# A change to a kernel

A Trainium2 kernel in Tile. Each change is traced through the code before it is run; then its result is given, and at the end why.

## The inputs

From the reference program:

~~~python
D_MODEL = 1024
BATCH = 1
SEQ = 256
DEPTH = 2
ATTN_HEADS = 16
HEAD_DIM = 64
ATTN_WIDTH = ATTN_HEADS * HEAD_DIM
IDX_HEADS = 8
IDX_DIM = 64
IDX_SCALE = (IDX_HEADS ** -0.5) * (IDX_DIM ** -0.5)
TOPK_MAX = 256
Q_BLOCK = 128
ROPE_THETA = 10000.0
D_INNER = 2 * D_MODEL
SSM_HEAD_DIM = 64
SSM_HEADS = D_INNER // SSM_HEAD_DIM
SSM_GROUPS = 4
HEADS_PER_GROUP = SSM_HEADS // SSM_GROUPS
D_STATE = 128
SSM_CONV = 4
SSM_CHUNK = 256
XBC_WIDTH = D_INNER + 2 * SSM_GROUPS * D_STATE
D_FF = 2816
FFN_CONV = 3
EPS = 1e-6
SPLITS = (ATTN_WIDTH, ATTN_WIDTH, ATTN_WIDTH, IDX_HEADS * IDX_DIM, IDX_DIM, IDX_HEADS,
          D_INNER, XBC_WIDTH, SSM_HEADS, D_MODEL, D_MODEL)
IN_WIDTH = sum(SPLITS)
SPLIT_POINTS = tuple(int(v) for v in np.cumsum(SPLITS)[:-1])
DEPTH_2 = 1
N_HEADS = D_MODEL // HEAD_DIM
N_MOBA = N_HEADS // 4
N_FOX = (N_HEADS - N_MOBA) // 2
N_DIL = N_HEADS - N_MOBA - N_FOX
N_ALIBI = N_MOBA + N_DIL
MOBA_BLOCK = 256
MOBA_TOPK = 3
MOBA_QCHUNK = 32
def setup_inputs(seed=0):
    out = dict(first_inputs(seed))
    for name, value in second_inputs(seed + 1).items():
        if name != "x":
            out[name + "_2"] = value
    return out
def setup_inputs(seed=0):
    import zlib
    import numpy as np
    out = dict(_drawn_inputs(seed))
    spreads = {}
    factors = {'q_norm_g': 7.449,
     'k_norm_g': 7.283,
     'ssm_conv_b': 8.0,
     'd_skip': 3.242,
     'ffn_conv_b': 8.0,
     'attn_norm_2': 2.978,
     'q_gain_2': 6.313,
     'k_gain_2': 6.254,
     'out_gain_2': 4.468,
     'mlp_norm_2': 3.542}
    for name, (base, spread) in spreads.items():
        noise = np.random.default_rng([zlib.crc32(name.encode()), seed]).standard_normal(out[name].shape)
        drawn = base * np.exp(spread * noise) if base else spread * noise
        out[name] = __import__('jax').numpy.asarray(drawn.astype(out[name].dtype))
    for name, factor in factors.items():
        out[name] = (out[name] * factor).astype(out[name].dtype)
    return out
~~~

## The kernel

This version passes the check below. Parts that the changes do not touch are left out, as marked.

~~~python
from contextlib import ExitStack
import numpy as np
import concourse.bass as bass
import concourse.tile as tile
from concourse import mybir
from concourse._compat import with_exitstack
F32 = mybir.dt.float32
F32R = mybir.dt.float32r
I32 = mybir.dt.int32
AF = mybir.ActivationFunctionType
OP = mybir.AluOpType
AX = mybir.AxisListType
P = 128
T = 256
TS = T + 2
D = 1024
KD = 8
HEADS = 16
HD = 64
IDX_HEADS = 8
# ... lines 21 to 27 left out
NEG = -1e30
# ... lines 29 to 42 left out
def block_stack(ctx: ExitStack, tc: tile.TileContext, A, out, dbg=None):
    nc = tc.nc
    pool = ctx.enter_context(tc.tile_pool(name="sb", bufs=1))
    psum = ctx.enter_context(tc.tile_pool(name="ps", bufs=1, space=bass.MemoryType.PSUM))
    def sb(shape, tag, dtype=F32, bufs=1):
        return pool.tile(list(shape), dtype, tag=tag, name=tag, bufs=bufs)
# ... lines 49 to 51 left out
    def ps_acc():
        wide["n"] += 1
        return ps_sd() if wide["on"] and wide["n"] % 2 else ps_mm()
    def ps_sd():
        return psum.tile([P, 512], F32, tag="sd", name="sd", bufs=4)
    V, S, G, TE = nc.vector, nc.scalar, nc.gpsimd, nc.tensor
    def show(name, ap):
        if dbg is not None and name in dbg:
            nc.gpsimd.dma_start(dbg[name], ap)
    def bc(ap, shape):
        return ap.broadcast_to(list(shape))
    kc = sb([P, 704], "kc")
    nc.sync.dma_start(kc, A["consts"])
    ident = kc[:, 0:128]
    tri_ones = kc[:, 128:384]
    cneg = kc[:, 384:640]
    ones = kc[:, 256:384]
    inv_freq = kc[:, 640:672]
    onehot = kc[0:64, 672:704]
# ... lines 71 to 87 stand in the diff
        y = sb([P, n], f"rsq{n}", F32, 5 if n > 2 else 2)
        G.tensor_tensor(y, v, nhalf[:, 0:n], op=OP.pow)
        return y
    def log1p_exp(u, shape, tag):
        a = sb(shape, tag + "a")
# ... lines 93 to 95 left out
        S.activation(a, a, AF.Exp, scale=-1.0)
        V.tensor_scalar(z, a, 2.0, None, op0=OP.add)
        V.reciprocal(z, z)
        V.tensor_tensor(z, a, z, op=OP.mult)
        V.tensor_tensor(a, z, z, op=OP.mult)
# ... lines 101 to 103 left out
        V.scalar_tensor_tensor(q, q, 1.0, z, op0=OP.add, op1=OP.mult)
# ... lines 105 to 125 left out
        V.tensor_scalar(half, ang, 0.5, None, op0=OP.mult)
        V.tensor_tensor(x2, half, half, op=OP.mult)
# ... lines 128 to 135 left out
        V.scalar_tensor_tensor(ps_, ps_, 1.0, half, op0=OP.add, op1=OP.mult)
# ... lines 137 to 141 left out
        V.scalar_tensor_tensor(sin, pc_, 1.0, ps_, op0=OP.add, op1=OP.mult)
        V.tensor_scalar(sin, sin, 2.0, None, op0=OP.mult)
        V.tensor_tensor(cos, ps_, ps_, op=OP.mult)
# ... lines 145 to 167 left out
    S.activation(ctmp, cact, AF.Tanh, scale=0.5)
    V.scalar_tensor_tensor(cact, ctmp, 1.0, cact, op0=OP.add, op1=OP.mult)
    class Stream:
        def __init__(self, ap):
            self.ap, self.at = ap, 0
# ... lines 173 to 185 left out
        V.tensor_tensor(lo, src, hi.bitcast(F32), op=OP.subtract)
    def cm(ws, n_tiles, kt_n, xh, xl, evac):
        total, at = n_tiles * kt_n, 0
        acc = None
        while at < total:
            nb = min(16, total - at)
            raw = ws.load(nb * 128)
            for h0 in range(0, nb, 8):
                hb = min(8, nb - h0)
                wh, wl = split(raw[:, h0 * 128:(h0 + hb) * 128], hb * 128)
                for b in range(hb):
                    n, k = divmod(at, kt_n)
                    if k == 0:
                        acc = ps_acc()[:, 0:T]
                    w = slice(b * 128, b * 128 + 128)
                    TE.matmul(acc, wh[:, w], xh(k), start=k == 0, stop=False)
                    TE.matmul(acc, wh[:, w], xl(k), start=False, stop=False)
                    TE.matmul(acc, wl[:, w], xh(k), start=False, stop=k == kt_n - 1)
                    if k == kt_n - 1:
                        evac(n, acc)
                    at += 1
                yield
    def tm(ws, width, xh, xl, evac):
        raw = ws.load(8 * width)
        acc = ps_mm()[:, 0:2 * width].rearrange("p (t n) -> p t n", t=2)
# ... lines 211 to 223 left out
    def first(ws, items, xh, xl, evacs):
        total = sum(i[1] for i in items)
        per = min(KD, 2048 // total)
        part = max(1, 1024 // total)
        acc = [ps_acc() for _ in items]
        for k0 in range(0, KD, per):
            raw = ws.load(per * total)
            for k1 in range(0, per, part):
                m = min(part, per - k1)
                wh, wl = split(raw[:, k1 * total:(k1 + m) * total], m * total)
                for j in range(m):
                    k = k0 + k1 + j
                    o = j * total
                    for a, it in zip(acc, items):
                        w = slice(o, o + it[1])
                        o += it[1]
                        if it[0] == "c":
# ... lines 241 to 243 left out
                            TE.matmul(a[0:it[1], c], wl[:, w], xh(k)[:, c], start=False, stop=k == KD - 1)
                            continue
                        for t in range(2):
# ... lines 247 to 250 left out
                            TE.matmul(b, xh(k)[:, tk], wl[:, w], start=False, stop=k == KD - 1 and t == 1)
                yield
        for a, it, ev in zip(acc, items, evacs):
            ev(a[0:it[1]] if it[0] == "c" else a[:, 0:2 * it[1]].rearrange("p (t n) -> p t n", t=2))
    def weave(dense, side):
# ... lines 256 to 258 left out
        for g, _ in dense:
            for _ in g:
                done += 1
                while at < len(side) and at * n < done * len(side):
                    side[at]()
                    at += 1
                background()
# ... lines 266 to 271 stand in the diff
            n += 1
            background()
            while items and items[0][0] <= n:
                items.pop(0)[1]()
        for i in items:
            i[1]()
# ... lines 278 to 282 left out
    def defer(steps, f):
        later.append([steps, f])
    def background():
        for d in later:
            d[0] -= 1
        while later and later[0][0] <= 0:
            later.pop(0)[1]()
        tick["n"] += 1
        if ada_work and tick["n"] >= tick["per"]:
            tick["n"] -= tick["per"]
            ada_work.pop(0)()
# ... lines 294 to 298 left out
    def ada_steps(l, tags=None):
        ws = Stream(A[f"ada{l}"])
        mod, gain = mods[l], gains[l]
        def step(i):
            def f():
                raw = sb([P, 2, 1024], tags[i], bufs=1) if tags else sb([P, 2, 1024], "raw", bufs=RAW)
                nc.sync.dma_start(raw.rearrange("p a b -> p (a b)"), ws.ap[:, i * 2048:(i + 1) * 2048])
                for j in range(2):
                    n = i + 8 * j if i < 8 else 2 * i + j
                    V.scalar_tensor_tensor(raw[:, j], raw[:, j], 0.5, cact, op0=OP.mult, op1=OP.mult,
                                           accum_out=mod[:, n:n + 1])
                if i < 8:
                    m, b_ = [x.rearrange("p (a b) -> p a b", b=8)[:, :, i] for x in (mod[:, 0:16], par[l][:, 0:16])]
                    V.tensor_tensor(m, m, b_, op=OP.add)
                    V.scalar_tensor_tensor(gain[:, i:i + 1], mod[:, 8 + i:9 + i], 1.0, pcol(l, "norm1_g")[:, i:i + 1],
                                           op0=OP.add, op1=OP.mult)
                    return
                s = slice(2 * i, 2 * i + 2)
                V.tensor_tensor(mod[:, s], mod[:, s], par[l][:, s], op=OP.add)
                if 16 <= i < 20:
                    c = 2 * i - 32
                    V.scalar_tensor_tensor(gain[:, 8 + c:10 + c], mod[:, s], 1.0, pcol(l, "norm2_g")[:, c:c + 2],
                                           op0=OP.add, op1=OP.mult)
# ... lines 322 to 329 stand in the diff
            S.activation(sq, x, AF.Square)
            if self.seen == 1:
                self.acc = sq
            elif self.seen < self.n:
# ... lines 334 to 355 stand in the diff
        def __init__(self):
            self.h = sb([P, KD, T], "H0", F32R)
            self.l = sb([P, KD, T], "H1", F32R)
        def add(self, k, rows, gain, shift):
            a = sb([P, T], "t1k", bufs=9)
            V.scalar_tensor_tensor(a, xT[:, k], gain[:, k:k + 1], rows, op0=OP.mult, op1=OP.mult)
            if shift is None:
                split_act(a, self.h[:, k], self.l[:, k])
                return
            S.activation(self.h[:, k], a, AF.Identity, bias=shift[:, k:k + 1])
            V.scalar_tensor_tensor(self.l[:, k], a, shift[:, k:k + 1], self.h[:, k].bitcast(F32),
                                   op0=OP.add, op1=OP.subtract)
        def all(self, rows, gain, shift):
            for k in range(KD):
                self.add(k, rows, gain, shift)
        def parts(self):
            return (lambda k: self.h[:, k]), (lambda k: self.l[:, k])
    class Scaled(Normed):
        def __init__(self, tags):
            self.h = sb([P, KD, TS], tags[0], F32R)
            self.l = sb([P, KD, TS], tags[1], F32R)
        def add(self, k, gain, shift):
            h, l = self.h[:, k], self.l[:, k]
            S.activation(h[:, 0:T], xT[:, k], AF.Copy, scale=gain[:, k:k + 1])
            V.scalar_tensor_tensor(l[:, 0:T], xT[:, k], gain[:, k:k + 1], h[:, 0:T].bitcast(F32),
                                   op0=OP.mult, op1=OP.subtract)
            if shift is not None:
# ... lines 383 to 392 stand in the diff
                S.activation(u, u, AF.Identity, bias=b)
            ev(n, u)
        return f
    def transpose_heads(src, dst, n_pairs):
        def f():
            pt = ps_sd()
            for j in range(n_pairs):
                for t in range(2):
                    TE.transpose(pt[:, j * T + t * P: j * T + (t + 1) * P], src[:, t, j * P:(j + 1) * P], ident)
            for j in range(n_pairs):
                S.copy(dst(j), pt[:, j * T:(j + 1) * T])
        defer(3, f)
    def rope(acc, nh, ct, st, res):
# ... lines 406 to 408 left out
        t2 = sb([P, 2, 256], "rp2", bufs=2)[:, :, 0:w].rearrange("p t (h d) -> p t h d", d=HD)
        def tab(x, lo, hi):
            return bc(x[:, :, lo:hi].unsqueeze(2), [P, 2, nh, hi - lo])
        V.tensor_tensor(t1, a4, tab(ct, 0, 64), op=OP.mult)
# ... lines 413 to 415 left out
    def head_rstd(acc, nh, tok=None):
        w = nh * HD
        sq = sb([P, 2, 256], "rp2", bufs=2)[:, :, 0:w]
        if tok is None:
            S.activation(sq, acc, AF.Square)
        else:
            for t in range(2):
                S.activation(sq[:, t], acc[:, t], AF.Square, scale=tok[:, t:t + 1])
        v = sb([P, 2 * nh], "hv", bufs=2)
        V.tensor_reduce(v, sq.rearrange("p t (h d) -> p (t h) d", d=HD), AX.X, OP.add)
        V.tensor_scalar(v, v, 1.0 / HD, EPS, op0=OP.mult, op1=OP.add)
        y = rsqrt(v, 2 * nh)
        if tok is not None:
            V.tensor_tensor(y.rearrange("p (t h) -> p t h", t=2), y.rearrange("p (t h) -> p t h", t=2),
                            bc(tok.unsqueeze(2), [P, 2, nh]), op=OP.mult)
        return y
    def by_head(dst, src, r, nh):
        V.tensor_tensor(dst.rearrange("p t (h d) -> p t h d", d=HD),
                        src.rearrange("p t (h d) -> p t h d", d=HD),
                        bc(r.rearrange("p (t h) -> p t h", t=2).unsqueeze(3), [P, 2, nh, HD]), op=OP.mult)
    def softmax_steps(p, qt, kt, v, logits, o_evac):
        st = {}
        def scores():
            pr = sb([P, 2, 384], "P0", bufs=2)
            nm = sb([P, 4], "nm", bufs=3)
            sm = sb([P, 4], "smx", bufs=3)
            for j in range(2):
                sc = ps_sd()
# ... lines 444 to 457 left out
        def turned():
# ... lines 459 to 461 left out
            pb = ps_sd()
            for j in range(2):
                TE.transpose(pa[:, j * P:(j + 1) * P], pr[:, j, 0:P], ident)
            for i in range(2):
                for j in range(2):
                    TE.transpose(pb[:, (i * 2 + j) * P:(i * 2 + j + 1) * P],
                                 pr[:, j, P + i * P:2 * P + i * P], ident)
            S.copy(pts[:, 0].rearrange("p j n -> p (j n)"), pa[:, 0:T])
            S.copy(pts[:, 1:3].rearrange("p i j n -> p (i j n)"), pb)
            st["pts"] = pts
        def values():
            pts = st["pts"]
            po = ps_sd()
            for j in range(2):
                h = 2 * p + j
                rows_ = slice(j * HD, (j + 1) * HD)
                hc = slice(h * HD, (h + 1) * HD)
                TE.matmul(po[rows_, 0:P], v[:, 0, hc], pts[:, 0, j], start=True, stop=True)
                TE.matmul(po[rows_, P:T], v[:, 0, hc], pts[:, 1, j], start=True, stop=False)
                TE.matmul(po[rows_, P:T], v[:, 1, hc], pts[:, 2, j], start=False, stop=True)
            o_evac(p, po[:, 0:T])
        return [scores, turned, values]
    def lo_tiles(n, tags):
        big = [sb([P, KD, T], g_, F32R) for g_ in tags]
# ... lines 486 to 488 left out
    def first_layer(l, norm, scaled):
        ws = Stream(A[f"w{l}"])
        mod, gain = mods[l], gains[l]
        rw = rows[:, l * 192:(l + 1) * 192]
        g1h = sb([P, 8], "g1h")
        nd = Normed()
        hh, hl = nd.parts()
        oa = None
        def ev_ga(n, acc):
            nonlocal oa
            if oa is None:
                oa = sb([P, KD, T], "O")
            S.activation(oa[:, n], acc, AF.Tanh, scale=0.5)
        if scaled is None:
            steps = ada_steps(0, ["S0", "S1", "M", "O", "B2", "B3", "S0", "S1"])
            g = first(ws, [("c", P, T)] * 4, hh, hl, [lambda acc, n=n: ev_ga(n, acc[:, 0:T]) for n in range(4)])
            for k in range(KD):
                steps[k]()
                nd.add(k, norm.rows, gain[:, 0:8], mod[:, 0:8])
                if k % 2 == 1:
                    next(g)
            run(g)
            constants()
# ... lines 512 to 520 stand in the diff
        cwh = sb([P, 24, 4], "cwh")
        cbh = sb([P, 24], "cbh")
        V.tensor_scalar(cwh.rearrange("p a b -> p (a b)"), pcol(l, "conv_w"), 0.5, None, op0=OP.mult)
        V.tensor_scalar(cbh, pcol(l, "conv_b"), 0.5, None, op0=OP.mult)
        qc, qs_ = rope_tables(rw[:, 64:128], -0.125, "rq")
# ... lines 526 to 536 left out
            def f(acc):
                r = sb([P, 2, 256], "rp1", bufs=2)
                rope(acc, 4, ic, is_, r)
                transpose_heads(r, lambda p: iqt[:, 2 * i + p], 2)
            return f
        def ev_misc(acc):
# ... lines 543 to 547 left out
            V.tensor_tensor(dtu, acc[:, :, 72:104], bc(rw[:, 0:32].unsqueeze(1), [P, 2, 32]), op=OP.add)
        qr = [None] * 4
        def ev_q(i):
            def f(acc):
                qr[i] = head_rstd(acc, 4)
                x = sb([P, 2, 256], "rp1", bufs=2)
                rope(acc, 4, qc, qs_, x)
                transpose_heads(x, lambda p: qk[2 * i + p], 2)
            return f
        def ev_k(i):
            def f(acc):
                r = head_rstd(acc, 4)
                x = sb([P, 2, 256], "rp1", bufs=2)
                rope(acc, 4, kc_, ks_, x)
                by_head(x, x, r, 4)
                transpose_heads(x, lambda p: qk[8 + 2 * i + p], 2)
            return f
        def ev_v(i):
            def f(acc):
                S.copy(v[:, :, i * 256:(i + 1) * 256], acc)
            return f
# ... lines 569 to 576 left out
        def index_scores(h):
            def f():
                r = slice(h % 2 * HD, (h % 2 + 1) * HD)
                sc = ps_sd()
                TE.matmul(sc[:, 0:P], iqt[r, h // 2, 0:P], ikt[r, 0:P], start=True, stop=True)
                TE.matmul(sc[:, P:384], iqt[r, h // 2, P:T], ikt[r, 0:T], start=True, stop=True)
                rl = sb([P, 384], "rp2", bufs=2)
                S.activation(rl, sc[:, 0:384], AF.Relu)
                for t in range(2):
                    o, w = SPAN[t]
                    prev = cneg[:, T - w:T] if h == 0 else work[t]
                    V.scalar_tensor_tensor(work[t], rl[:, o:o + w], iw[:, t, h:h + 1], prev,
                                           op0=OP.mult, op1=OP.add)
            return f
        def keep(t):
            def f():
                o, w = SPAN[t]
                for _ in range(N_KEEP // 8):
                    m8 = sb([P, 8], "m8", bufs=2)
                    V.max(m8, work[t])
                    V.match_replace(work[t], m8, work[t], TAKEN)
                V.tensor_scalar(work[t], work[t], -2e38, -NEG, op0=OP.is_gt, op1=OP.mult)
                V.tensor_tensor(amask[:, o:o + w], work[t], cneg[:, T - w:T], op=OP.subtract)
            return f
        side = [index_scores(h) for h in range(IDX_HEADS)] + [keep(0), keep(1)]
# ... lines 602 to 607 left out
        def logits(p, t, j, sc, dst, nm, sm):
            o, w = SPAN[t]
            h4 = 2 * p % 4 + j
            V.tensor_tensor_reduce(dst, sc, amask[:, o:o + w], qr[p // 2][:, 4 * t + h4:4 * t + h4 + 1], 3e38,
                                   op0=OP.add, op1=OP.min, accum_out=nm)
            S.activation(dst, dst, AF.Exp, scale=-1.0, bias=nm, accum_out=sm)
        for p in range(8):
            side += softmax_steps(p, qk[p], qk[8 + p], v, logits, o_evac)
        xs = [sb([P, KD, T], f"S{i}") for i in range(2)]
        bcm = sb([P, KD, T], "M")
        def ev_xbc(n, acc):
            ch = n + 16 if n < 8 else n - 8
            dst = bcm[:, n] if n < 8 else xs[ch // 8][:, ch % 8]
            c = sb([P, T], "t1k", bufs=9)
            S.activation(c, acc, AF.Identity, scale=cwh[:, ch, 3:4], bias=cbh[:, ch:ch + 1])
# ... lines 623 to 627 left out
            V.scalar_tensor_tensor(dst, th, 1.0, c, op0=OP.add, op1=OP.mult)
        def ev_z(n, acc):
            th = sb([P, T], "t1k", bufs=9)
            S.activation(th, acc, AF.Tanh, scale=0.5)
            V.scalar_tensor_tensor(th, th, 1.0, acc, op0=OP.add, op1=OP.mult)
            x = xs[n // 8][:, n % 8]
            V.tensor_tensor(x, x, th, op=OP.mult)
        weave([(group(i), 6) for i in range(1, 4)] + [(cm(ws, 24, 8, hh, hl, ev_xbc), 24)], side)
        if l == 0:
            show("amask", amask), show("at0", ath[0].bitcast(F32)), show("xs", xs[0][:, 0])
# ... lines 638 to 640 left out
        core = {}
        def steps_dt():
# ... lines 643 to 647 left out
            S.activation(ae, rw[:, 32:64], AF.Exp)
            a2 = sb([P, 2, 2, 32], "a2")
            for t in range(2):
                for d in range(2):
                    V.scalar_tensor_tensor(a2[:, t, d], dt[:, t], -1.0, ae, op0=OP.mult, op1=OP.mult)
            pc = ps_sd()
            TE.matmul(pc[0:64, 0:T], a2[:, 0].rearrange("p a b -> p (a b)"), tri_ones, start=True, stop=False)
# ... lines 655 to 664 stand in the diff
            ncs = sb([P, 2, 32], "ncs")
            V.tensor_scalar(ncs.rearrange("p a b -> p (a b)"), pn[:, 0:64], -1.0, None, op0=OP.mult)
            core.update(dt=dt, cs2=cs2, ncs=ncs)
        def group_start(g):
            def f():
                pcb = ps_sd()
# ... lines 671 to 677 stand in the diff
                    for j in range(4):
                        c = 4 * g + j
                        TE.transpose(px[:, j * P:(j + 1) * P], xs[c // 8][:, c % 8, t * P:(t + 1) * P], ident)
                    V.tensor_tensor(xd[:, t].rearrange("p (h d) -> p h d", d=HD),
                                    px.rearrange("p (h d) -> p h d", d=HD),
                                    bc(core["dt"][:, t, 8 * g:8 * g + 8].unsqueeze(2), [P, 8, HD]), op=OP.mult)
# ... lines 684 to 722 stand in the diff
        tg = {}
        def ev_gate(n, acc):
            th = sb([P, T], "tg", bufs=3)
            S.activation(th, acc, AF.Tanh, scale=0.5)
# ... lines 727 to 754 stand in the diff
        ml = sb([P, KD, T], "S1", F32R)
        def ev_os(i):
            def f(n, acc):
                k = 2 * i + n
                b = sb([P, T], "t1k", bufs=9)
                V.scalar_tensor_tensor(b, tg[n], 1.0, acc, op0=OP.add, op1=OP.mult)
                G.tensor_tensor(oa[:, k], oa[:, k], b, op=OP.add)
                split_act(oa[:, k], mh[:, k], ml[:, k])
            return f
        for i in range(4):
# ... lines 765 to 771 stand in the diff
            norm.add(xT[:, n])
            sc.add(n, gain[:, 8:16], mod[:, 24:32])
        wide["on"] = True
        run(first(ws, [("c", P, T)] * 4, lambda k: mh[:, k], lambda k: ml[:, k],
                  [lambda acc, n=n: ev_out(n, acc[:, 0:T]) for n in range(4)]))
        run(cm(ws, 4, 8, lambda k: mh[:, k], lambda k: ml[:, k], lambda n, acc: ev_out(n + 4, acc)))
# ... lines 778 to 780 left out
        hh, hl = nd.parts()
# ... lines 782 to 788 left out
        def ev_up(n, acc):
# ... lines 790 to 793 left out
            S.activation(c, acc, AF.Identity, scale=w3[:, 2:3], bias=b_)
# ... lines 795 to 799 left out
                return
            th = sb([P, T], "t1k", bufs=9)
            S.activation(th, c, AF.Tanh)
            V.scalar_tensor_tensor(th, th, 1.0, c, op0=OP.add, op1=OP.mult)
# ... lines 804 to 818 stand in the diff
            norm2.add(xT[:, n])
            if l == 0:
                sc.add(n, gains[1][:, 0:8], mods[1][:, 0:8])
            else:
                sc.add(n, par2[:, 0:8], None)
        pace(2)
        run(cm(ws, 8, 22, lambda k: ph[k], lambda k: pl[k], ev_down))
        show(f"x{l}", xT)
        return norm2, sc
    def second_layer(norm, sc):
# ... lines 829 to 831 left out
        ws = Stream(A["w2"])
        nd = Normed()
        hh, hl = nd.parts()
        qk = [sb([P, T], f"Q{i}") for i in range(16)]
        v = sb([P, 2, 1024], "B2")
        gains = sb([P, 2, 1024], "B3")
# ... lines 838 to 864 stand in the diff
        def ev_g(n, acc):
            S.activation(gf[:, n], acc, AF.Tanh, scale=0.5)
        wide["on"] = False
        gate = {}
        raw = ws.load(48)
        wh, wl = split(raw[:, 0:48], 48)
        def forget_logits():
            acc = ps_sd()[0:6, 0:T]
            for k in range(KD):
                w = slice(6 * k, 6 * k + 6)
                TE.matmul(acc, wh[:, w], hh(k), start=k == 0, stop=False)
                TE.matmul(acc, wh[:, w], hl(k), start=False, stop=False)
                TE.matmul(acc, wl[:, w], hh(k), start=False, stop=k == 7)
            ft = sb([6, T], "t1k", bufs=9)
            S.copy(ft, acc)
            gate["ft"] = ft
        def forget_log():
            pf = ps_sd()
            for t in range(2):
                TE.transpose(pf[:, t * 6:(t + 1) * 6], gate["ft"][:, t * P:(t + 1) * P], ident[0:6, 0:6])
            V.tensor_tensor(fx, pf[:, 0:12].rearrange("p (t h) -> p t h", t=2),
                            bc(rows[:, 384:390].unsqueeze(1), [P, 2, 6]), op=OP.add)
# ... lines 887 to 893 left out
        def forget_sums():
            lf = gate["lf"]
            pc = ps_sd()
            TE.matmul(pc[0:32, 0:T], lf[:, 0], tri_ones, start=True, stop=False)
            TE.matmul(pc[0:32, P:T], lf[:, 1], tri_ones[:, 0:P], start=False, stop=True)
            cum = sb([32, T], "csf")
            S.copy(cum, pc[0:32, 0:T])
            gate["cum"] = cum
        def forget_tables():
            cum = gate["cum"]
            pn = ps_sd()
            for t in range(2):
                TE.transpose(pn[:, t * 32:(t + 1) * 32], cum[:, t * P:(t + 1) * P], ident[0:32, 0:32])
            gate["cumt"] = sb([P, 2, 32], "ncs")
            V.tensor_copy(gate["cumt"].rearrange("p a b -> p (a b)"), pn[:, 0:64])
            gate["mask"] = sb([P, N_FOX, T], "M")
            for h in range(N_FOX):
                pf = ps_sd()
                TE.matmul(pf[:, 0:T], bc(ident[0:32, h:h + 1], [32, P]), cum, start=True, stop=True)
                V.tensor_copy(gate["mask"][:, h], pf[:, 0:T])
        y = sb([P, KD, T], "S0")
        def o_evac(p, po):
            S.copy(y[:, p], po)
        def logits(p):
            def f(p, t, j, sc, dst, nm, sm):
                h = 2 * p + j
                w = SPAN[t][1]
                lo = T - w
                if N_MOBA <= h < N_MOBA + N_FOX:
                    f_ = h - N_MOBA
                    V.scalar_tensor_tensor(dst, sc, gate["cumt"][:, t, f_:f_ + 1], gate["mask"][:, f_, 0:w],
                                           op0=OP.add, op1=OP.subtract)
                    V.tensor_tensor_reduce(dst, dst, cneg[:, lo:T], -1.0, 3e38, op0=OP.add, op1=OP.min, accum_out=nm)
                    S.activation(dst, dst, AF.Exp, scale=-1.0, bias=nm, accum_out=sm)
                    return
                dil = h >= N_MOBA + N_FOX
                slope = SLOPES[h - N_MOBA - N_FOX] if dil else SLOPES[N_DIL + h]
                tab = dist_dil if dil else dist
                V.scalar_tensor_tensor(dst, tab[:, lo:T], slope, sc, op0=OP.mult, op1=OP.add)
                V.tensor_reduce(nm, dst, AX.X, OP.max, negate=True)
                if not dil:
                    S.activation(dst, dst, AF.Exp, bias=nm, accum_out=sm)
                else:
                    S.activation(dst, dst, AF.Exp, bias=nm)
                    V.scalar_tensor_tensor(dst, dst, 1.0, mult_dil[:, lo:T], op0=OP.mult, op1=OP.mult,
                                           accum_out=sm)
            return f
        og = sb([P, KD], "og")
        V.tensor_copy(og, par2[:, 8:16])
        V.tensor_scalar(og[:, 2:5], par2[:, 10:13], 0.5, None, op0=OP.mult)
# ... lines 944 to 960 stand in the diff
                for e in evs:
                    yield from tm(ws, 256, hh, hl, ev_v(i) if e == 2 else ev_qk(i, e))
            yield from cm(ws, 3, 8, hh, hl, ev_g)
        pair = [softmax_steps(p, qk[p], qk[8 + p], v, logits(p), o_evac) for p in range(8)]
        at = {0: (4, 5, 6), 1: (5, 6, 7), 2: (8, 11, 12), 3: (9, 12, 13), 4: (12, 17, 18), 5: (14, 18, 19),
# ... lines 966 to 975 stand in the diff
            norm.add(xT[:, n])
            sc.add(n, par2[:, 16:24], None)
        wide["on"] = True
        run(first(ws, [("c", P, T)] * 4, lambda k: yh[k], lambda k: yl[k],
                  [lambda acc, n=n: ev_out(n, acc[:, 0:T]) for n in range(4)]))
        run(cm(ws, 4, 8, lambda k: yh[k], lambda k: yl[k], lambda n, acc: ev_out(n + 4, acc)))
        show("x2", xT)
        nd = Normed()
        hh, hl = nd.parts()
        ph = pl = None
        def ev_up(n, acc):
            r = sb([P, T], "t1k", bufs=9)
# ... lines 988 to 996 stand in the diff
        run(g)
        run(cm(ws, 28, 8, hh, hl, lambda n, acc: ev_up(n + 4, acc)))
        def ev_down(n, acc):
            V.tensor_tensor(xT[:, n], acc, xT[:, n], op=OP.add)
            nc.scalar.dma_start(out[:, n], xT[:, n])
        run(cm(ws, 8, 32, lambda k: ph[k], lambda k: pl[k], ev_down))
    norm, scaled = Norm(KD, 1.0 / D, True), None
    for k in range(KD):
        norm.add(xT[:, k])
    nc.sync.dma_start(par[0], A["par0"])
    for l in range(2):
        norm, scaled = first_layer(l, norm, scaled)
    second_layer(norm, scaled)
def _cm(w, tiles=None):
    k, n = w.shape
    b = w.reshape(k // P, P, n // P, P).transpose(1, 2, 0, 3)
    if tiles is not None:
        b = b[:, tiles]
    return b.reshape(P, -1)
def _first(ws):
    return _tm(np.concatenate(ws, axis=1))
def _tm(w):
    return w.reshape(KD, P, -1).transpose(1, 0, 2).reshape(P, -1)
def _cols(v):
    return v.reshape(-1, P).T
def _pack_first(i, l):
    w = i["w_in"][l]
    ga, gm = w[:, 8808:9832], w[:, 9832:10856]
    parts = [_first([ga[:, 128 * n:128 * n + 128] for n in range(4)]), _tm(w[:, 3072:3328]), _tm(w[:, 3328:3584]),
             _tm(np.concatenate([w[:, 3584:3656], w[:, 8776:8808]], axis=1))]
    parts += [_tm(w[:, c + 256 * j:c + 256 * j + 256]) for j in range(4) for c in (0, 1024, 2048)]
    parts += [_cm(w[:, 5704:8776], list(range(16, 24)) + list(range(16)))]
    parts += [_cm(ga, [4, 5, 6, 7]), _cm(i["w_attn_o"][l])]
    parts.append(_cm(w[:, 3656:5704]))
    for j in range(4):
        parts += [_cm(gm, [2 * j, 2 * j + 1]), _cm(i["w_ssm_o"][l], [2 * j, 2 * j + 1])]
    up = i["w_up"][l]
    parts += [_first([i["w_out"][l][:, 128 * n:128 * n + 128] for n in range(4)]), _cm(i["w_out"][l], [4, 5, 6, 7]), _first([up[:, 128 * n:128 * n + 128] for n in (0, 22, 1, 23)]),
              _cm(up, [t for n in range(2, 22) for t in (n, 22 + n)]), _cm(i["w_down"][l])]
    return np.concatenate(parts, axis=1)
def _pack_second(i):
    w = i["w_in_2"][0]
    parts = [_first([w[:, c:c + 256] for c in (0, 1024, 2048)]), _tm(w[:, 3072:3078])]
    parts += [_tm(w[:, 1024 * c + 256 * j:1024 * c + 256 * j + 256])
              for j, cs in ((1, (0, 1)), (2, (0, 1)), (1, (2,)), (3, (0, 1)), (2, (2,)), (3, (2,))) for c in cs]
    up = i["w_up_2"][0]
    parts += [_cm(w[:, 3078:3462]), _first([i["w_out_2"][0][:, 128 * n:128 * n + 128] for n in range(4)]), _cm(i["w_out_2"][0], [4, 5, 6, 7]), _first([up[:, 128 * n:128 * n + 128] for n in range(4)]),
              _cm(up, list(range(4, 32))), _cm(i["w_down_2"][0])]
    return np.concatenate(parts, axis=1)
# ... lines 1046 to 1064 left out
def _layout(i):
# ... lines 1066 to 1071 left out
    rows = []
# ... lines 1073 to 1102 left out
~~~

## The check

Each version is built for the chip and then run in the instruction-level simulator with its race detector on. The run must end, and the outputs must be finite and agree with the reference within bounds. A version can fail by a data race, a semaphore race, a deadlock, NaN or inf, wrong values, a read of memory that it has not written, or a refusal by the build. The simulator fills memory that was never written with NaN and refuses most reads of bytes that still belong to an earlier tile. Tile gives a tile its slot at its first write; tiles of one tag take their slots in the order in which the code first writes them, while other ready work may be reordered; a deadlock over slots is found when the kernel is built.

## Change 1, to the kernel above

~~~diff
--- before.py
+++ after.py
@@ -71,17 +71,12 @@
     par = [sb([P, PCW], f"par{l}") for l in range(2)]
     par2 = sb([P, 24], "par2")
     rows = sb([P, 390], "rows")
-    identr = sb([P, 128], "identr", F32R)
-    maskr = sb([P, 384], "maskr", F32R)
     onehotr = sb([64, 32], "onehotr", F32R)
     def constants():
         nc.sync.dma_start(rows, A["rows"].partition_broadcast(P))
         nc.sync.dma_start(par[1], A["par1"])
         nc.sync.dma_start(par2, A["par2"])
-        V.tensor_copy(identr, ident)
         V.tensor_copy(onehotr, onehot)
-        for o, lo in ((0, 0), (P, P), (T, 0)):
-            V.tensor_scalar(maskr[:, o:o + P], tri_ones[:, lo:lo + P], -1.0, -NEG, op0=OP.add, op1=OP.mult)
     nhalf = sb([P, 8], "nhalf")
     G.memset(nhalf, -0.5)
     def rsqrt(v, n):
@@ -266,6 +261,10 @@
         while at < len(side):
             side[at]()
             at += 1
+    def some(g, n):
+        for _ in range(n):
+            next(g)
+            background()
     def run(g, items=()):
         items, n = list(items), 0
         for _ in g:
@@ -322,8 +321,8 @@
             return f
         return [step(i) for i in range(24)]
     class Norm:
-        def __init__(self, n, inv_n, keep=False):
-            self.n, self.inv_n, self.seen, self.keep = n, inv_n, 0, keep
+        def __init__(self, n, inv_n, keep=False, then=None):
+            self.n, self.inv_n, self.seen, self.keep, self.then = n, inv_n, 0, keep, then
         def add(self, x):
             self.seen += 1
             sq = sb([P, T], "nacc" if self.seen == 1 else "t1k", bufs=2 if self.seen == 1 else 9)
@@ -334,22 +333,32 @@
                 G.tensor_tensor(self.acc, self.acc, sq, op=OP.add)
             if self.seen < self.n:
                 return
+            self.last = sq
+            if self.then is None:
+                self.sums()
+                self.spread()
+                return
+            defer(1, self.sums)
+            defer(2, self.spread)
+        def sums(self):
             ss = ps_sd()
-            for i, a in enumerate((self.acc, sq)):
+            for i, a in enumerate((self.acc, self.last)):
                 for t in range(2):
                     TE.matmul(ss[:, t:t + 1], a[:, t * P:(t + 1) * P], ones[:, 0:1],
                               start=i == 0 and t == 0, stop=i == 1 and t == 1)
             v = sb([P, 2], "nv", bufs=2)
             V.tensor_scalar(v, ss[:, 0:2], self.inv_n, EPS, op0=OP.mult, op1=OP.add)
-            y = rsqrt(v, 2)
-            self.tok = y
+            self.tok = rsqrt(v, 2)
+        def spread(self):
             pb = ps_sd()
             for t in range(2):
-                TE.matmul(pb[:, t * P:(t + 1) * P], bc(y[:, t:t + 1], [P, P]), ident, start=True, stop=True)
+                TE.matmul(pb[:, t * P:(t + 1) * P], bc(self.tok[:, t:t + 1], [P, P]), ident, start=True, stop=True)
             self.rows = pb[:, 0:T]
             if self.keep:
                 self.rows = sb([P, T], "nrows")
                 S.copy(self.rows, pb[:, 0:T])
+            if self.then is not None:
+                self.then(self.rows)
     xT = sb([P, KD, T], "X")
     nc.scalar.dma_start(xT, A["xT"])
     class Normed:
@@ -383,10 +392,10 @@
                 c = bc(shift[:, k:k + 1], [P, 2])
                 V.tensor_copy(h[:, T:TS], c)
                 V.tensor_tensor(l[:, T:TS], c, h[:, T:TS].bitcast(F32), op=OP.subtract)
-    def behind(rows, shifted, ev, n):
+    def behind(norm, shifted, ev, n):
         def f(acc):
             u = sb([P, T], "t1k", bufs=9)
-            V.tensor_tensor(u, acc[:, 0:T], rows, op=OP.mult)
+            V.tensor_tensor(u, acc[:, 0:T], norm.rows, op=OP.mult)
             if shifted:
                 b = sb([P, 1], "sft", bufs=4)
                 V.tensor_copy(b, acc[:, T:T + 1])
@@ -512,9 +521,8 @@
             rotary()
         else:
             g = first(ws, [("c", P, TS)] * 4, *scaled.parts(),
-                      [behind(norm.rows, True, ev_ga, n) for n in range(4)])
-            for _ in range(4):
-                next(g)
+                      [behind(norm, True, ev_ga, n) for n in range(4)])
+            some(g, 4)
             nd.all(norm.rows, gain[:, 0:8], mod[:, 0:8])
             run(g)
         wide["on"] = False
@@ -655,10 +663,9 @@
             TE.matmul(pc[0:64, P:T], a2[:, 1].rearrange("p a b -> p (a b)"), tri_ones[:, 0:P], start=False, stop=True)
             csf = sb([64, T], "csf")
             S.copy(csf, pc[0:64, 0:T])
-            cs2 = sb([64, 384], "cs2", F32R)
-            V.tensor_copy(cs2[:, 0:T], csf)
-            V.tensor_tensor(cs2[32:64, 0:T], csf[32:64], cs2[32:64, 0:T].bitcast(F32), op=OP.subtract)
-            V.tensor_copy(cs2[:, T:384], cs2[:, P:T].bitcast(F32))
+            cs2 = sb([64, T], "cs2", F32R)
+            V.tensor_copy(cs2, csf)
+            V.tensor_tensor(cs2[32:64], csf[32:64], cs2[32:64].bitcast(F32), op=OP.subtract)
             pn = ps_sd()
             for t in range(2):
                 TE.transpose(pn[:, t * 32:(t + 1) * 32], csf[0:32, t * P:(t + 1) * P], ident[0:32, 0:32])
@@ -671,7 +678,8 @@
                 TE.matmul(pcb[:, 0:T], bcm[:, g, 0:P], bcm[:, 4 + g], start=True, stop=True)
                 TE.matmul(pcb[:, T:384], bcm[:, g, P:T], bcm[:, 4 + g, P:T], start=True, stop=True)
                 cb = sb([P, 384], "rp1", bufs=2)
-                S.copy(cb, pcb[:, 0:384])
+                V.tensor_tensor(cb[:, 0:T], pcb[:, 0:T], tri_ones, op=OP.mult)
+                V.tensor_tensor(cb[:, T:384], pcb[:, T:384], tri_ones[:, 0:P], op=OP.mult)
                 xd = sb([P, 2, 512], "PT", bufs=2)
                 for t in range(2):
                     px = ps_sd()
@@ -684,39 +692,46 @@
                 core.update(cb=cb, xd=xd)
             return f
         def pair(c):
-            def f():
+            w = {}
+            def weights():
+                pd = ps_sd()
+                e = sb([P, 2, 384], "P0", bufs=2)
+                for j in range(2):
+                    h = 2 * c + j
+                    p = pd[:, j * T:(j + 1) * T]
+                    TE.matmul(p, bc(onehotr[:, h:h + 1], [64, P]), core["cs2"], start=True, stop=True)
+                    S.activation(e[:, j, 0:T], p, AF.Abs, bias=core["ncs"][:, 0, h:h + 1])
+                    S.activation(e[:, j, T:384], p[:, P:T], AF.Abs, bias=core["ncs"][:, 1, h:h + 1])
+                S.activation(e, e, AF.Exp, scale=-1.0)
+                V.tensor_tensor(e, e, bc(core["cb"].unsqueeze(1), [P, 2, 384]), op=OP.mult)
+                w["w"], w["xd"] = e, core["xd"]
+            def product():
                 py = ps_sd()
                 for j in range(2):
                     h = 2 * c + j
-                    pd = ps_sd()
-                    TE.matmul(pd[:, 0:384], bc(onehotr[:, h:h + 1], [64, P]), core["cs2"], start=True, stop=False)
-                    TE.matmul(pd[:, 0:384], identr, maskr, start=False, stop=True)
-                    e = sb([P, 384], "rp2", bufs=2)
-                    S.activation(e[:, 0:T], pd[:, 0:T], AF.Exp, bias=core["ncs"][:, 0, h:h + 1])
-                    S.activation(e[:, T:384], pd[:, T:384], AF.Exp, bias=core["ncs"][:, 1, h:h + 1])
-                    w = e
-                    V.tensor_tensor(w, e, core["cb"], op=OP.mult)
                     r = slice(j * HD, (j + 1) * HD)
                     hc = slice((h % 8) * HD, (h % 8 + 1) * HD)
-                    TE.matmul(py[r, 0:T], core["xd"][:, 0, hc], w[:, 0:T], start=True, stop=False)
-                    TE.matmul(py[r, P:T], core["xd"][:, 1, hc], w[:, T:384], start=False, stop=True)
+                    TE.matmul(py[r, 0:T], w["xd"][:, 0, hc], w["w"][:, j, 0:T], start=True, stop=False)
+                    TE.matmul(py[r, P:T], w["xd"][:, 1, hc], w["w"][:, j, T:384], start=False, stop=True)
                 x = xs[c // 8][:, c % 8]
                 V.scalar_tensor_tensor(x, x, pcol(l, "d_skip")[:, c:c + 1], py[:, 0:T], op0=OP.mult, op1=OP.add)
-            return f
+            return weights, product
+        def group_items(g):
+            a, b = zip(*[pair(c) for c in range(4 * g, 4 * g + 4)])
+            return [group_start(g), a[0], a[1], b[0], a[2], b[1], a[3], b[2], b[3]]
         def group_end(g):
-            def f():
-                tiles = [xs[c // 8][:, c % 8] for c in range(4 * g, 4 * g + 4)]
-                nm = Norm(4, 0.25 / 512)
-                for x in tiles:
-                    nm.add(x)
-                pb = nm.rows
+            def then(rows):
                 if g % 2 == 0:
                     yl.append(sb([P, KD, T], ("B2", "B3")[g // 2], F32R))
                 for c in range(4 * g, 4 * g + 4):
                     x = xs[c // 8][:, c % 8]
-                    V.scalar_tensor_tensor(x, x, gs[:, c:c + 1], pb, op0=OP.mult, op1=OP.mult)
+                    V.scalar_tensor_tensor(x, x, gs[:, c:c + 1], rows, op0=OP.mult, op1=OP.mult)
                     yh.append(sb([P, T], f"Q{c}", F32R))
                     split_act(x, yh[c], yl[c // 8][:, c % 8])
+            def f():
+                nm = Norm(4, 0.25 / 512, then=then)
+                for c in range(4 * g, 4 * g + 4):
+                    nm.add(xs[c // 8][:, c % 8])
             return f
         gs = sb([P, 16], "gs")
         V.tensor_scalar(gs, pcol(l, "ssm_g"), 0.5, None, op0=OP.mult)
@@ -727,28 +742,16 @@
             tg[n % 2] = th
         def ev_oa(n, acc):
             V.scalar_tensor_tensor(oa[:, n], oa[:, n], 1.0, acc, op0=OP.add, op1=OP.mult)
-        side = [steps_dt]
-        for g in range(2):
-            side += [group_start(g)] + [pair(c) for c in range(4 * g, 4 * g + 4)]
+        side = [steps_dt] + group_items(0) + group_items(1)
         ada_work.extend(ada_steps(l)[8:24])
         if l == 0:
             ada_work.extend(ada_steps(1)[0:8])
         pace(3.4 if l == 0 else 3.6)
         weave([(cm(ws, 4, 8, hh, hl, lambda n, acc: ev_ga(4 + n, acc)), 4),
                (cm(ws, 8, 8, lambda k: ath[k], lambda k: atl[k], ev_oa), 8)], side)
-        side = []
-        for g in range(2, 4):
-            side += [group_start(g)] + [pair(c) for c in range(4 * g, 4 * g + 4)]
-        zgen = cm(ws, 16, 8, hh, hl, ev_z)
-        for c in range(16):
-            if c % 2 == 0 or c % 8 == 1:
-                side.pop(0)()
-            next(zgen)
-            background()
-            if c % 4 == 3:
-                group_end(c // 4)()
-        for _ in zgen:
-            pass
+        side = group_items(2) + group_items(3)
+        items = [(1 + 14 * i // 17, f) for i, f in enumerate(side)] + [(4 * g + 4, group_end(g)) for g in range(4)]
+        run(cm(ws, 16, 8, hh, hl, ev_z), sorted(items, key=lambda x: x[0]))
         if l == 0:
             show("oa", oa[:, 0]), show("y0", xs[0][:, 0]), show("dt", core["dt"]), show("ncs", core["ncs"])
         mh = sb([P, KD, T], "S0", F32R)
@@ -765,7 +768,7 @@
             run(cm(ws, 2, 8, hh, hl, ev_gate))
             run(cm(ws, 2, 16, lambda k: yh[k], lambda k: yl[k // 8][:, k % 8], ev_os(i)))
         V.tensor_scalar(g1h, mod[:, 16:24], 0.5, None, op0=OP.mult)
-        norm = Norm(KD, 1.0 / D, True)
+        norm = Norm(KD, 1.0 / D, True, lambda r: None)
         sc = Scaled(("M", "O"))
         def ev_out(n, acc):
             V.scalar_tensor_tensor(xT[:, n], acc, g1h[:, n:n + 1], xT[:, n], op0=OP.mult, op1=OP.add)
@@ -804,15 +807,14 @@
             V.tensor_tensor(th, th, val[0], op=OP.mult)
             split_act(th, ph[i], pl[i])
         pace(1e9)
-        g = first(ws, [("c", P, TS)] * 4, *sc.parts(), [behind(norm.rows, True, ev_up, n) for n in range(4)])
-        for _ in range(4):
-            next(g)
+        g = first(ws, [("c", P, TS)] * 4, *sc.parts(), [behind(norm, True, ev_up, n) for n in range(4)])
+        some(g, 4)
         nd.all(norm.rows, gain[:, 8:16], mod[:, 24:32])
         ph = hi_tiles(22, ("M",))
         pl = lo_tiles(22, ("B2", "B3", "S0"))
         run(g)
         run(cm(ws, 40, 8, hh, hl, lambda n, acc: ev_up(n + 4, acc)))
-        norm2 = Norm(KD, 1.0 / D, True)
+        norm2 = Norm(KD, 1.0 / D, True, lambda r: None)
         sc = Scaled(("S1", "O"))
         def ev_down(n, acc):
             V.scalar_tensor_tensor(xT[:, n], acc, mod[:, 40 + n:41 + n], xT[:, n], op0=OP.mult, op1=OP.add)
@@ -838,27 +840,26 @@
         nc.sync.dma_start(gains, A["gains2"].partition_broadcast(P))
         V.tensor_scalar(gains[:, 0], gains[:, 0], 0.125, None, op0=OP.mult)
         fx = sb([P, 2, 6], "fx")
-        def ev_qk(i, which, tok=None):
+        def ev_qk(i, which, late=None):
             def f(acc):
-                r = head_rstd(acc, 4, tok)
+                r = head_rstd(acc, 4, late and late.tok)
                 x = sb([P, 2, 256], "rp1", bufs=2)
                 V.tensor_tensor(x, acc, bc(gains[:, which, i * 256:(i + 1) * 256].unsqueeze(1), [P, 2, 256]),
                                 op=OP.mult)
                 by_head(x, x, r, 4)
                 transpose_heads(x, lambda p: qk[8 * which + 2 * i + p], 2)
             return f
-        def ev_v(i, tok=None):
+        def ev_v(i, late=None):
             def f(acc):
                 dst = v[:, :, i * 256:(i + 1) * 256]
-                if tok is None:
+                if late is None:
                     S.copy(dst, acc)
                     return
                 for t in range(2):
-                    S.activation(dst[:, t], acc[:, t], AF.Copy, scale=tok[:, t:t + 1])
-            return f
-        g = first(ws, [("t", 256)] * 3, *sc.parts(), [ev_qk(0, 0, norm.tok), ev_qk(0, 1, norm.tok), ev_v(0, norm.tok)])
-        for _ in range(8):
-            next(g)
+                    S.activation(dst[:, t], acc[:, t], AF.Copy, scale=late.tok[:, t:t + 1])
+            return f
+        g = first(ws, [("t", 256)] * 3, *sc.parts(), [ev_qk(0, 0, norm), ev_qk(0, 1, norm), ev_v(0, norm)])
+        some(g, 8)
         nd.all(norm.rows, par2[:, 0:8], None)
         run(g)
         gf = sb([P, 3, T], "O")
@@ -944,17 +945,18 @@
         yh = [None] * KD
         yl = [None] * KD
         def group_norm(a, b):
-            def f():
-                nm = Norm(b - a, 1.0 / (128 * (b - a)))
+            def then(rows):
                 for k in range(a, b):
-                    nm.add(y[:, k])
-                for k in range(a, b):
-                    V.scalar_tensor_tensor(y[:, k], y[:, k], og[:, k:k + 1], nm.rows, op0=OP.mult, op1=OP.mult)
+                    V.scalar_tensor_tensor(y[:, k], y[:, k], og[:, k:k + 1], rows, op0=OP.mult, op1=OP.mult)
                     if a == 2:
                         V.scalar_tensor_tensor(y[:, k], gf[:, k - 2], 1.0, y[:, k], op0=OP.add, op1=OP.mult)
                     yh[k] = sb([P, T], f"Q{k}", F32R)
                     yl[k] = sb([P, T], f"Q{8 + k}", F32R)
                     split_act(y[:, k], yh[k], yl[k])
+            def f():
+                nm = Norm(b - a, 1.0 / (128 * (b - a)), then=then)
+                for k in range(a, b):
+                    nm.add(y[:, k])
             return f
         def group_steps():
             for i, evs in ((1, (0, 1)), (2, (0, 1)), (1, (2,)), (3, (0, 1)), (2, (2,)), (3, (2,))):
@@ -966,10 +968,10 @@
               6: (18, 19, 20), 7: (19, 20, 21)}
         items = [(at[p][i], pair[p][i]) for p in range(8) for i in range(3)]
         items += [(1, forget_logits), (2, forget_log), (4, forget_sums), (5, forget_tables),
-                  (9, group_norm(0, 2)), (21, group_norm(2, 5)), (22, group_norm(5, 8))]
+                  (9, group_norm(0, 2)), (19, group_norm(2, 5)), (21, group_norm(5, 8))]
         run(group_steps(), sorted(items, key=lambda x: x[0]))
         show("y2", y)
-        norm = Norm(KD, 1.0 / D, True)
+        norm = Norm(KD, 1.0 / D, True, lambda r: None)
         sc = Scaled(("S1", "O"))
         def ev_out(n, acc):
             V.tensor_tensor(xT[:, n], acc, xT[:, n], op=OP.add)
@@ -988,9 +990,8 @@
             S.activation(r, acc, AF.Relu)
             G.tensor_tensor(r, r, r, op=OP.mult)
             split_act(r, ph[n], pl[n])
-        g = first(ws, [("c", P, T)] * 4, *sc.parts(), [behind(norm.rows, False, ev_up, n) for n in range(4)])
-        for _ in range(4):
-            next(g)
+        g = first(ws, [("c", P, T)] * 4, *sc.parts(), [behind(norm, False, ev_up, n) for n in range(4)])
+        some(g, 4)
         nd.all(norm.rows, par2[:, 16:24], None)
         ph = hi_tiles(32, ("S0", "S1"))
         pl = lo_tiles(32, ("B2", "B3", "M", "O"))
~~~

### Trace

1. Hunks in order.
 - Constants: tiles `identr`, `maskr` and their writes go.
 - New helper `some(g, n)`: `next` plus `background()`.
 - `Norm`: split into `sums` and `spread`, deferred by 1 and 2 when `then` is given. Touches tags nacc, t1k, nv, rsq2, nrows and PSUM tag sd.
 - `behind`: takes the Norm object.
 - `first_layer` start: uses `some(g, 4)`.
 - `cs2`: [64,384] becomes [64,256].
 - `group_start`: cb is masked by `tri_ones` on Vector.
 - `pair`: becomes `weights` and `product`, e is [P,2,384] in tag P0, one sd bank for two heads.
 - `group_end`: deferred `then`.
 - Side lists: `group_items`; the z loop becomes `run` with items.
 - Norms of `ev_out`, `ev_down`: deferred.
 - `ev_qk`, `ev_v`: read `late.tok`.
 - `group_norm`: deferred, at 19 and 21 instead of 21 and 22.

2. Removed tiles. `identr` and `maskr` were read in the old `pair` matmul, which is gone. No printed line still names them. The left-out lines are not shown.

3. Decay values. Formerly exp(cs_t - cs_s) with an added -1e30 mask. Now `AF.Abs` with bias ncs, then `AF.Exp, scale=-1.0`. `a2` is dt times -1 times exp, so cs falls with t and the difference is at most 0 for t >= s; there -|x| equals x. For t < s the exponential is finite, at most 1, and must be zeroed. cb[:,0:T] is sources 0..127 by targets 0..255, multiplied by tri_ones (triangle, then ones). cb[:,T:384] is sources and targets 128..255, multiplied by tri_ones[:,0:P]. That matches the mask offsets `(0,0),(P,P),(T,0)` of the old loop, so the values agree.

4. Shapes in `weights`. pd is 512 fp32, one bank. Head j writes columns 256j..256j+255 from cs2 [64,256], K=64. Second block reads p[:,P:T], the columns formerly duplicated at cs2[:,T:384]. e gets 256+128 columns for each j, so all 768 are written before Exp reads them. Does the second `start=True` spoil head 0? The Trainium skill's PSUM page says first_mm clears bits over the bank, not data, and head 0 accumulates nothing later. ScalarE reading head 0 while TensorE writes head 1 is the same bank; Tile tracks same-bank pairs of engines and orders them. In `group_start`, Vector's multiply by `tri_ones` has one PSUM input, which is legal.

5. Slots of P0 (2). Order per group: start, a0, a1, b0, a2, b1, a3, b2, b3. a2 writes after b0 has read slot 0; a3 after b1; the next group's a0 after b2. At most two are live, and each reader is traced before the third write. `w["xd"]` is captured in `weights`, and xd has two buffers. cb (rp1, 2 buffers) is read only inside `weights`, ahead of the next start. No slot cycle.

6. z phase timing. `cm(ws, 16, 8)` gives 128 blocks, 16 yields; ev_z(c) runs in step c+1, before that step's items. `product(c)` must therefore be placed at n <= c, as it needs unscaled x. Placement is 1+14*i//17:
 - i=3 (c=8): n=3; i=5 (c=9): 5; i=7 (c=10): 6; i=8 (c=11): 7.
 - i=9 is group_start(3): 8, before ev_z(12) in step 13.
 - i=12 (c=12): 10; i=14 (c=13): 12; i=16 (c=14): 1+224//17=14; i=17 (c=15): 1+238//17=15.
 All hold; the last two have no slack. group_end(g) at 4g+4 follows ev_z(4g+3) in that same step.

7. group_end(3) comes at n=16, after the last background. Are yh[12..15] present when read? `run(cm(ws, 2, 8, hh, hl, ev_gate))` gives 2 yields: the first background runs `sums`, the second `spread` and `then`. Only afterwards does the 16-deep product read yh[k] and yl[k // 8]. mh and ml take S0 and S1 in ev_os, later still, so every xs reader is traced first.

8. Layer norms. The eighth `norm.add` falls in the last step of `cm(ws,4,8)` or `cm(ws,8,22)` (176 blocks, 22 steps). Its background runs `sums`; the first background in `some` runs `spread`. `first` over 512 columns has per=4, part=2, so 4 yields, and evacuation comes at the fifth. For [256]*3 it has per=2, part=1, so 8 yields. norm.rows exists at `nd.all`, norm.tok at ev_qk. rsq2 has 2 buffers and head_rstd uses n=8, another tag. `self.last` is a t1k tile held over one background, well under 9 allocations.

9. PSUM during `first` with wide on: ps_acc alternates, so 2 of 4 accumulators hold sd. `ss` was written earlier, or takes the third slot, and `pb` the fourth. Neither waits for an accumulator. No deadlock appears.

10. Second layer. Do gf reads precede ev_g? The body of `tm` is left out, but the `at` table fits two yields each: 9*2=18, then `cm(ws,3,8)` at 19, 20, 21. group_norm(2,5) at 19 runs `sums` in background 20 and `spread` in 21, after ev_g(2) in step 21. Its y inputs end at step 18.

11. group_norm(5,8) at 21 sorts stably after pair 7's `values`, also 21. Its deferrals run inside the next `first`: step 1 reads k=0,1, then `sums`; step 2 reads k=2,3, then `spread` fills yh[5..7]; step 3 reads k=4,5. Filled in time. Q5..Q7 and Q13..Q15 had their last score reads at step 19. gf's tag O is rewritten only in ev_out.

12. Does the FIFO of `later` hold a Norm back? At 9, the transposes deferred in step 8 fire in background 10, then `sums` in the same one, `spread` in 11. No matmul reads yh[0] before the next `first`.

13. Extra backgrounds from `some` can only bring ada steps earlier; the z phase still has 16. The body of `pace` is left out.

14. Weighing: no fault found. The riskiest new access is gf in the deferred `then` of group_norm(2,5), closed by `(19, group_norm(2, 5))` plus the two deferrals landing on step 21; next is product(15) at n=15. What remains is the hidden `tm` yield count. The version is expected to pass.

Verdict before the run: it passes the check (chance of passing: 86 in 100).

### Result

The version passed the check.

## Why change 1 passed

A near version produced NaN or inf:

~~~text
NonfiniteError: dt.float32@sd_3161_set:[[512, 128], [1, 256]]_acted has 349 nonfinite elements, 1.0650634765625%
~~~

From that version to this one:

~~~diff
--- before.py
+++ after.py
@@ -701,7 +701,8 @@
                     p = pd[:, j * T:(j + 1) * T]
                     TE.matmul(p, bc(onehotr[:, h:h + 1], [64, P]), core["cs2"], start=True, stop=True)
-                    S.activation(e[:, j, 0:T], p, AF.Exp, bias=core["ncs"][:, 0, h:h + 1])
-                    S.activation(e[:, j, T:384], p[:, P:T], AF.Exp, bias=core["ncs"][:, 1, h:h + 1])
-                V.scalar_tensor_tensor(e, e, 1.0, bc(core["cb"].unsqueeze(1), [P, 2, 384]), op0=OP.min, op1=OP.mult)
+                    S.activation(e[:, j, 0:T], p, AF.Abs, bias=core["ncs"][:, 0, h:h + 1])
+                    S.activation(e[:, j, T:384], p[:, P:T], AF.Abs, bias=core["ncs"][:, 1, h:h + 1])
+                S.activation(e, e, AF.Exp, scale=-1.0)
+                V.tensor_tensor(e, e, bc(core["cb"].unsqueeze(1), [P, 2, 384]), op=OP.mult)
                 w["w"], w["xd"] = e, core["xd"]
             def product():
~~~

The delicate place is the decay in `weights`. The old additive mask (`maskr`, -1e30 for source after target) is gone, so ScalarE now sees differences of both signs. `a2` is `dt` times -1 times `ae`, so the running sum falls with position. For a target at or after its source the difference is at most 0. For a target before its source it is positive and can be large.

The near version applied `AF.Exp` to that directly and clamped afterwards with `op0=OP.min`. Its message fits: the view is `[[512, 128], [1, 256]]` on an `sd` tile, the shape of `p`, and 349 of 128*256 = 32768 elements is 1.0650634765625%. The result of an activation was already nonfinite, before the clamp could act. Which head it was is not printed.

Here `AF.Abs` followed by `S.activation(e, e, AF.Exp, scale=-1.0)` keeps every exponential at most 1 and leaves the wanted ones unchanged, up to rounding. The unwanted ones are finite and meet zeros, because `cb` is multiplied by `tri_ones` and `tri_ones[:, 0:P]`. The rule, no nonfinite result of an activation even on the way, comes from the check and the message. In the kernel before the change, `maskr` drove those exponents to -1e30 before the `Exp`.

On a chip. No chip run of this version is shown, and a pass in the simulator leaves that open.

The trace in hindsight. The forecast was right. Step 3 decided it: "there -|x| equals x", and for t < s the exponential is "finite, at most 1" and is zeroed through `cb`. The bound of 1 is what the near version lacked; it multiplied by `cb` as well.

The recounts hold: `product` for c=14 and c=15 at n=14 and n=15, 16 yields in the z phase, and 4 and 8 yields in `first`.

Step 10 took two yields per `tm` from the `at` table, 9*2 = 18, since that body is left out. Step 12's transposes "deferred in step 8" rest on the same guess. Step 13 left the body of `pace` open. The pass settles for the simulator that the deferred norms found `gf`, `yh` and `norm.rows` in time.

To carry over. When a mask moves from before an exponential to after it, check the exponent's sign on the masked entries. Under this check a later `min` or a zero factor does not help if the `Exp` itself has already overflowed, because the simulator stops at the nonfinite result.
